# Opening schedule: filter, modulation and small filter-column loads rearranged across the queues

A Trainium2 kernel in raw Bass, reviewed for correctness before it was run.

## The reference

~~~python
import math
import jax, jax.numpy as jnp
from jax import lax
import numpy as np
D_MODEL = 1024
BATCH = 1
SEQ = 256
DEPTH = 2
GRID_W = 64
CTX_LEN = 256
EPS = 1e-6
N_MOD = 6
HEAD_DIM = 64
N_Q_HEADS = 8
N_KV_HEADS = 2
Q_PER_KV = N_Q_HEADS // N_KV_HEADS
WINDOW = 128
ATTN_BLOCK = 128
BAND = 3 * ATTN_BLOCK
ROPE_BASE = 10000.0
FNET_GROUPS = 4
FNET_GROUP_DIM = 128
FNET_WIDTH = FNET_GROUPS * FNET_GROUP_DIM
HYENA_WIDTH = 512
HYENA_ORDER = 2
SHORT_CONV = 3
FILTER_EMB = 33
FILTER_BANDS = (FILTER_EMB - 1) // 2
FILTER_HIDDEN = 64
DECAY_TARGET = 1e-2
FAST_DECAY_PCT = 0.3
SLOW_DECAY_PCT = 1.5
ATTN_WIDTH = N_Q_HEADS * HEAD_DIM
KV_WIDTH = N_KV_HEADS * HEAD_DIM
N_BRANCHES = 3
Q_OFF = 0
K_OFF = Q_OFF + ATTN_WIDTH
V_OFF = K_OFF + KV_WIDTH
F_OFF = V_OFF + KV_WIDTH
H_OFF = F_OFF + FNET_WIDTH
G_OFF = H_OFF + (HYENA_ORDER + 1) * HYENA_WIDTH
IN_WIDTH = G_OFF + N_BRANCHES * D_MODEL
N_EXPERTS = 16
N_GROUPS = 4
EXPERTS_PER_GROUP = N_EXPERTS // N_GROUPS
TOP_K = 2
EXPERT_FF = 1024
EXPERT_BLOCK = 128
kernel_name = 'hybrid_gated_attn_fnet_hyena_moe_dit'
def rms_norm(x, g):
    xf = x.astype(jnp.float32)
    y = xf * lax.rsqrt(jnp.mean(xf * xf, axis=-1, keepdims=True) + EPS)
    return (y * g.astype(jnp.float32)).astype(x.dtype)
def modulate(h, shift, scale):
    return h * (1 + scale) + shift
def axial_rope(x, rows, cols):
    n_freq = HEAD_DIM // 4
    freqs = ROPE_BASE ** (-jnp.arange(n_freq, dtype=jnp.float32) / n_freq)
    def rotate(xa, pos):
        ang = pos.astype(jnp.float32)[:, None] * freqs
        cos = jnp.cos(ang)[None, :, None, :]
        sin = jnp.sin(ang)[None, :, None, :]
        x1, x2 = xa[..., :n_freq], xa[..., n_freq:]
        return jnp.concatenate([x1 * cos - x2 * sin, x1 * sin + x2 * cos], axis=-1)
    half = HEAD_DIM // 2
    out = jnp.concatenate([rotate(x[..., :half], rows), rotate(x[..., half:], cols)], axis=-1)
    return out.astype(x.dtype)
def banded_attention(q, k, v, kc, vc, sink):
    bsz, n = q.shape[:2]
    nb = n // ATTN_BLOCK
    scale = HEAD_DIM ** -0.5
    qb = q.reshape(bsz, nb, ATTN_BLOCK, N_KV_HEADS, Q_PER_KV, HEAD_DIM)
    pad = ((0, 0), (ATTN_BLOCK, ATTN_BLOCK), (0, 0), (0, 0))
    def band(t):
        tb = jnp.pad(t, pad).reshape(bsz, nb + 2, ATTN_BLOCK, N_KV_HEADS, HEAD_DIM)
        return jnp.concatenate([tb[:, :-2], tb[:, 1:-1], tb[:, 2:]], axis=2)
    kb, vb = band(k), band(v)
    s_band = jnp.einsum('bnqhgd,bnkhd->bnhgqk', qb, kb).astype(jnp.float32) * scale
    qpos = jnp.arange(n, dtype=jnp.int32).reshape(nb, ATTN_BLOCK)
    kpos = (jnp.arange(nb, dtype=jnp.int32)[:, None] - 1) * ATTN_BLOCK + jnp.arange(BAND, dtype=jnp.int32)[None, :]
    kp = kpos[:, None, :]
    valid = (kp >= 0) & (kp < n) & (jnp.abs(kp - qpos[:, :, None]) <= WINDOW)
    s_band = jnp.where(valid[None, :, None, None], s_band, jnp.finfo(jnp.float32).min)
    s_ctx = jnp.einsum('bnqhgd,bchd->bnhgqc', qb, kc).astype(jnp.float32) * scale
    s_sink = jnp.broadcast_to(sink.astype(jnp.float32).reshape(1, 1, N_KV_HEADS, Q_PER_KV, 1, 1),
                              s_band.shape[:-1] + (1,))
    p = jax.nn.softmax(jnp.concatenate([s_band, s_ctx, s_sink], axis=-1), axis=-1)
    n_ctx = kc.shape[1]
    p_band = p[..., :BAND].astype(v.dtype)
    p_ctx = p[..., BAND:BAND + n_ctx].astype(v.dtype)
    o = jnp.einsum('bnhgqk,bnkhd->bnqhgd', p_band, vb) + jnp.einsum('bnhgqc,bchd->bnqhgd', p_ctx, vc)
    return o.reshape(bsz, n, ATTN_WIDTH)
def context_attention(q, kc, vc, sink):
    bsz, n = q.shape[:2]
    scale = HEAD_DIM ** -0.5
    qg = q.reshape(bsz, n, N_KV_HEADS, Q_PER_KV, HEAD_DIM)
    s = jnp.einsum('bqhgd,bkhd->bhgqk', qg, kc).astype(jnp.float32) * scale
    s_sink = jnp.broadcast_to(sink.astype(jnp.float32).reshape(1, N_KV_HEADS, Q_PER_KV, 1, 1), s.shape[:-1] + (1,))
    p = jax.nn.softmax(jnp.concatenate([s, s_sink], axis=-1), axis=-1)[..., :-1]
    o = jnp.einsum('bhgqk,bkhd->bqhgd', p.astype(vc.dtype), vc)
    return o.reshape(bsz, n, ATTN_WIDTH)
def fourier_mix(u):
    bsz, n, _ = u.shape
    ug = u.astype(jnp.float32).reshape(bsz, n, FNET_GROUPS, FNET_GROUP_DIM)
    y = jnp.fft.fft2(ug, axes=(1, 3), norm='ortho').real
    return y.reshape(bsz, n, FNET_WIDTH).astype(u.dtype)
def short_conv(u, w, b):
    up = jnp.pad(u, ((0, 0), (1, 1), (0, 0)))
    return up[:, :-2] * w[0] + up[:, 1:-1] * w[1] + up[:, 2:] * w[2] + b
def hyena_filters(n, w1, b1, freq, w2, b2, w3):
    pos = jnp.arange(n, dtype=jnp.float32)
    t = pos / max(n - 1, 1)
    omega = 2.0 * math.pi * pos / n
    bands = jnp.linspace(1e-4, FILTER_BANDS - 1, FILTER_BANDS, dtype=jnp.float32)
    feats = jnp.concatenate([t[:, None], jnp.cos(omega[:, None] * bands), -jnp.sin(omega[:, None] * bands)], axis=-1)
    h = jnp.sin(freq * (feats @ w1 + b1))
    h = jnp.sin(freq * (h @ w2 + b2))
    h = (h @ w3).reshape(n, HYENA_ORDER, 2, HYENA_WIDTH)
    deltas = jnp.abs(jnp.linspace(math.log(DECAY_TARGET) / SLOW_DECAY_PCT, math.log(DECAY_TARGET) / FAST_DECAY_PCT,
                                  HYENA_WIDTH, dtype=jnp.float32))
    h = h * jnp.exp(-t[:, None] * deltas)[:, None, None, :]
    fwd, bwd = h[:, :, 0], h[:, :, 1]
    k = jnp.concatenate([fwd, jnp.zeros_like(fwd[:1]), bwd[:0:-1]], axis=0)
    return k / jnp.sum(jnp.abs(k), axis=0, keepdims=True)
def fft_long_conv(u, k):
    n = u.shape[1]
    uf = jnp.fft.rfft(u, n=2 * n, axis=1)
    kf = jnp.fft.rfft(k, n=2 * n, axis=0)
    return jnp.fft.irfft(uf * kf[None], n=2 * n, axis=1)[:, :n]
def hyena_mix(u, conv_w, conv_b, filt, hyena_bias):
    n = u.shape[1]
    z = short_conv(u, conv_w, conv_b).astype(jnp.float32)
    v, x1, x2 = jnp.split(z, HYENA_ORDER + 1, axis=-1)
    k = hyena_filters(n, *filt)
    bias = hyena_bias.astype(jnp.float32)
    y = v
    for o, gate in enumerate((x1, x2)):
        y = gate * (fft_long_conv(y, k[:, o]) + y * bias[o])
    return y.astype(u.dtype)
def mix_tokens(p, kc, vc, pos, sink, conv_w, conv_b, filt, hyena_bias, w_ba, w_bf, w_bh, w_out):
    bsz, n, _ = p.shape
    q = p[..., Q_OFF:K_OFF].reshape(bsz, n, N_Q_HEADS, HEAD_DIM)
    if pos is None:
        ya = context_attention(q, kc, vc, sink)
    else:
        rows, cols = pos
        k = p[..., K_OFF:V_OFF].reshape(bsz, n, N_KV_HEADS, HEAD_DIM)
        v = p[..., V_OFF:F_OFF].reshape(bsz, n, N_KV_HEADS, HEAD_DIM)
        ya = banded_attention(axial_rope(q, rows, cols), axial_rope(k, rows, cols), v, kc, vc, sink)
    yf = fourier_mix(p[..., F_OFF:H_OFF])
    yh = hyena_mix(p[..., H_OFF:G_OFF], conv_w, conv_b, filt, hyena_bias)
    ga, gf, gh = jnp.split(jax.nn.sigmoid(p[..., G_OFF:]), N_BRANCHES, axis=-1)
    merged = ga * (ya @ w_ba) + gf * (yf @ w_bf) + gh * (yh @ w_bh)
    return merged @ w_out
def moe_ffn(h, w_router, b_router, w_gate, w_up, w_down):
    shape = h.shape
    tok = h.reshape(-1, D_MODEL)
    n_tok = tok.shape[0]
    aff = jax.nn.sigmoid((tok @ w_router).astype(jnp.float32))
    biased = (aff + b_router.astype(jnp.float32)).reshape(n_tok, N_GROUPS, EXPERTS_PER_GROUP)
    group_score = lax.top_k(biased, TOP_K)[0].sum(axis=-1)
    g_sel = jnp.argmax(group_score, axis=-1).astype(jnp.int32)
    in_group = jnp.take_along_axis(biased, g_sel[:, None, None], axis=1)[:, 0]
    e_idx = g_sel[:, None] * EXPERTS_PER_GROUP + lax.top_k(in_group, TOP_K)[1]
    w_sel = jnp.take_along_axis(aff, e_idx, axis=1)
    w_sel = w_sel / jnp.sum(w_sel, axis=-1, keepdims=True)
    n_asg = n_tok * TOP_K
    flat_e = e_idx.reshape(-1)
    flat_tok = jnp.repeat(jnp.arange(n_tok, dtype=jnp.int32), TOP_K)
    order = jnp.argsort(flat_e)
    se = flat_e[order]
    counts = jnp.bincount(flat_e, length=N_EXPERTS)
    padded = (counts + EXPERT_BLOCK - 1) // EXPERT_BLOCK * EXPERT_BLOCK
    pad_end = jnp.cumsum(padded)
    pad_start = pad_end - padded
    start = jnp.cumsum(counts) - counts
    dest = pad_start[se] + jnp.arange(n_asg, dtype=jnp.int32) - start[se]
    n_rows = -(-n_asg // EXPERT_BLOCK) * EXPERT_BLOCK + N_EXPERTS * EXPERT_BLOCK
    n_blk = n_rows // EXPERT_BLOCK
    row_tok = jnp.full((n_rows,), n_tok, jnp.int32).at[dest].set(flat_tok[order])
    row_w = jnp.zeros((n_rows,), jnp.float32).at[dest].set(w_sel.reshape(-1)[order])
    blk_expert = jnp.minimum(
        jnp.searchsorted(pad_end, jnp.arange(n_blk, dtype=pad_end.dtype) * EXPERT_BLOCK, side='right'),
        N_EXPERTS - 1)
    tok_pad = jnp.concatenate([tok, jnp.zeros((1, D_MODEL), tok.dtype)], axis=0)
    xs = tok_pad[row_tok].reshape(n_blk, EXPERT_BLOCK, D_MODEL)
    def expert_block(args):
        xb, e = args
        hb = jax.nn.silu(xb @ w_gate[e]) * (xb @ w_up[e])
        return hb @ w_down[e]
    ys = lax.map(expert_block, (xs, blk_expert)).reshape(n_rows, D_MODEL)
    out = jnp.zeros((n_tok + 1, D_MODEL), ys.dtype).at[row_tok].add(ys * row_w[:, None].astype(ys.dtype))
    return out[:n_tok].reshape(shape)
def setup_inputs(seed: int = 0) -> dict:
    key = jax.random.key(seed)
    ks = jax.random.split(key, 32)
    D = D_MODEL
    L = DEPTH
    def nrm(k, shape, scale):
        return scale * jax.random.normal(k, shape, jnp.float32)
    return {
        'x': nrm(ks[0], (BATCH, SEQ, D), 1.0),
        'c': nrm(ks[1], (BATCH, D), 1.0),
        'ctx': nrm(ks[2], (BATCH, CTX_LEN, D), 1.0),
        'c_ctx': nrm(ks[3], (D,), 1.0),
        'w_mod': nrm(ks[4], (L, D, N_MOD * D), 0.5 * D ** -0.5),
        'b_mod': nrm(ks[5], (L, N_MOD * D), 0.02),
        'norm_mix': 1.0 + nrm(ks[6], (L, D), 0.02),
        'norm_ffn': 1.0 + nrm(ks[7], (L, D), 0.02),
        'w_in': nrm(ks[8], (L, D, IN_WIDTH), D ** -0.5),
        'attn_sink': nrm(ks[9], (L, N_Q_HEADS), 0.5),
        'conv_w': nrm(ks[10], (L, SHORT_CONV, (HYENA_ORDER + 1) * HYENA_WIDTH), SHORT_CONV ** -0.5),
        'conv_b': nrm(ks[11], (L, (HYENA_ORDER + 1) * HYENA_WIDTH), 0.02),
        'filt_w1': nrm(ks[12], (L, FILTER_EMB, FILTER_HIDDEN), FILTER_EMB ** -0.5),
        'filt_b1': nrm(ks[13], (L, FILTER_HIDDEN), 0.02),
        'filt_freq': 1.0 + nrm(ks[14], (L, FILTER_HIDDEN), 0.02),
        'filt_w2': nrm(ks[15], (L, FILTER_HIDDEN, FILTER_HIDDEN), FILTER_HIDDEN ** -0.5),
        'filt_b2': nrm(ks[16], (L, FILTER_HIDDEN), 0.02),
        'filt_w3': nrm(ks[17], (L, FILTER_HIDDEN, HYENA_ORDER * 2 * HYENA_WIDTH), FILTER_HIDDEN ** -0.5),
        'hyena_bias': nrm(ks[18], (L, HYENA_ORDER, HYENA_WIDTH), 0.5),
        'w_branch_attn': nrm(ks[19], (L, ATTN_WIDTH, D), ATTN_WIDTH ** -0.5),
        'w_branch_fnet': nrm(ks[20], (L, FNET_WIDTH, D), FNET_WIDTH ** -0.5),
        'w_branch_hyena': nrm(ks[21], (L, HYENA_WIDTH, D), HYENA_WIDTH ** -0.5),
        'w_out': nrm(ks[22], (L, D, D), D ** -0.5),
        'w_router': nrm(ks[23], (D, N_EXPERTS), D ** -0.5),
        'b_router': nrm(ks[24], (N_EXPERTS,), 0.01),
        'w_exp_gate': nrm(ks[25], (L, N_EXPERTS, D, EXPERT_FF), D ** -0.5),
        'w_exp_up': nrm(ks[26], (L, N_EXPERTS, D, EXPERT_FF), D ** -0.5),
        'w_exp_down': nrm(ks[27], (L, N_EXPERTS, EXPERT_FF, D), EXPERT_FF ** -0.5),
        'norm_final': 1.0 + nrm(ks[28], (D,), 0.02),
    }
def reference(x, c, ctx, c_ctx, w_mod, b_mod, norm_mix, norm_ffn, w_in, attn_sink, conv_w, conv_b,
              filt_w1, filt_b1, filt_freq, filt_w2, filt_b2, filt_w3, hyena_bias,
              w_branch_attn, w_branch_fnet, w_branch_hyena, w_out,
              w_router, b_router, w_exp_gate, w_exp_up, w_exp_down, norm_final):
    bsz, n_lat, _ = x.shape
    n_ctx = ctx.shape[1]
    ROWS = n_lat // GRID_W
    rows = jnp.repeat(jnp.arange(ROWS, dtype=jnp.int32), GRID_W)
    cols = jnp.tile(jnp.arange(GRID_W, dtype=jnp.int32), ROWS)
    xl, xc = x, ctx
    silu_c = jax.nn.silu(c)
    silu_cc = jax.nn.silu(c_ctx)
    for l in range(DEPTH):
        last = l == DEPTH - 1
        mod_l = jnp.split(silu_c @ w_mod[l] + b_mod[l], N_MOD, axis=-1)
        mod_c = jnp.split(silu_cc @ w_mod[l] + b_mod[l], N_MOD, axis=-1)
        sh1, sc1, g1, sh2, sc2, g2 = [m[:, None, :] for m in mod_l]
        csh1, csc1, cg1, csh2, csc2, cg2 = mod_c
        filt = (filt_w1[l], filt_b1[l], filt_freq[l], filt_w2[l], filt_b2[l], filt_w3[l])
        mixer_weights = (attn_sink[l], conv_w[l], conv_b[l], filt, hyena_bias[l],
                         w_branch_attn[l], w_branch_fnet[l], w_branch_hyena[l], w_out[l])
        hl = modulate(rms_norm(xl, norm_mix[l]), sh1, sc1)
        hc = modulate(rms_norm(xc, norm_mix[l]), csh1, csc1)
        if last:
            kv_c = hc @ w_in[l][:, K_OFF:F_OFF]
        else:
            pc = hc @ w_in[l]
            kv_c = pc[..., K_OFF:F_OFF]
        kc = kv_c[..., :KV_WIDTH].reshape(bsz, n_ctx, N_KV_HEADS, HEAD_DIM)
        vc = kv_c[..., KV_WIDTH:].reshape(bsz, n_ctx, N_KV_HEADS, HEAD_DIM)
        pl = hl @ w_in[l]
        xl = xl + g1 * mix_tokens(pl, kc, vc, (rows, cols), *mixer_weights)
        if not last:
            xc = xc + cg1 * mix_tokens(pc, kc, vc, None, *mixer_weights)
        experts = (w_exp_gate[l], w_exp_up[l], w_exp_down[l])
        h2l = modulate(rms_norm(xl, norm_ffn[l]), sh2, sc2)
        xl = xl + g2 * moe_ffn(h2l, w_router, b_router, *experts)
        if not last:
            h2c = modulate(rms_norm(xc, norm_ffn[l]), csh2, csc2)
            xc = xc + cg2 * moe_ffn(h2c, w_router, b_router, *experts)
    return rms_norm(xl, norm_final)
_drawn_inputs = setup_inputs
def setup_inputs(seed=0):
    import zlib
    import numpy as np
    out = dict(_drawn_inputs(seed))
    spreads = {}
    factors = {'norm_mix': 2.902,
     'attn_sink': 64.0,
     'conv_b': 8.0,
     'filt_b1': 8.0,
     'filt_freq': 8.0,
     'filt_b2': 5.009,
     'norm_final': 7.356}
    for name, (base, spread) in spreads.items():
        noise = np.random.default_rng([zlib.crc32(name.encode()), seed]).standard_normal(out[name].shape)
        drawn = base * np.exp(spread * noise) if base else spread * noise
        out[name] = __import__('jax').numpy.asarray(drawn.astype(out[name].dtype))
    for name, factor in factors.items():
        out[name] = (out[name] * factor).astype(out[name].dtype)
    return out
~~~

## The kernel before

This version passed the check below.

Parts that the change does not touch are left out, as marked.

~~~python
from contextlib import ExitStack
import concourse.bass as bass
from concourse import mybir
F32 = mybir.dt.float32
F32R = mybir.dt.float32r
I32 = mybir.dt.int32
ALU = mybir.AluOpType
ACT = mybir.ActivationFunctionType
AX = mybir.AxisListType
P = 128
D = 1024
KB = D // P
SEQ = 256
DEPTH = 2
HD = 64
NH = 8
NKV = 2
NE = 16
EPS = 1e-6
HY = 512
CH = 512
SLOT = KB * CH
HALF = SLOT // 2
N_RAW, N_SPLIT = 6, 3
N_BANK = 7
MOD_BANK = 7
UNIT = 4 * CH
PER_EXPERT = 12
PER_LAYER = PER_EXPERT * NE
W_OFF = {"q": 0, "kv": 512, "f": 768, "v": 1280, "x1": 1792, "x2": 2304, "ga": 2816, "gf": 3840, "gh": 4864}
ROWS_PER_PART = 64
OVER_BLOCKS = [3, 1]
MAGIC = 12582912.0
TWO_PI = (6.28125, 0.0019350051879882812, 3.019915981956753e-07)
INV_2PI = 0.15915494309189535
PI = 3.1415925
C_ID, C_TRI, C_ONE = 0, 128, 256
C_DFT = 384
C_INV = C_DFT + 2 * 6 * P
C_ROPE = C_INV + 4 * SEQ
C_MASK = C_ROPE + 2 * 4 * HD
C_EXP = C_MASK + 2 * 512
C_END = C_EXP + 64
# ... lines 44 to 46 left out
def plan_jobs(l):
    T = tokens_of(l)
    S = list(range(len(T) // 2))
# ... lines 50 to 102 left out
        for half in range(2):
            job("dve", "mT", l, tb, half)
    for k in range(len(T) + 2):
        if k < len(T):
            for n in range(2):
                job("dve", "o", l, n, T[k])
        if 1 <= k <= len(T):
            for half in range(2):
                job("act", "hT", l, 1, T[k - 1], half)
        if k >= 2:
            job("act", "r", l, T[k - 2])
    job("dve", "cnt", l)
    job("dve", "tot", l)
    return out
def filter_jobs(l, g):
    taps = [[("f3", l, o, sign, tt) for sign in (1, 0) for tt in range(2)] for o in range(2)]
    spec = [[("fk", l, o, b) for b in range(5)] for o in range(2)]
    return [[("fl", l, 1)], [("fl", l, 2)], taps[0], [("fn", l, 0)], spec[0] + taps[1], [("fn", l, 1)], spec[1]][g]
GROUPS = [(l, part) for l in range(DEPTH) for part in range(3)]
SCALE_ROWS = [(2, 3), (), (0, 1)]
BIAS_LOADS = [4 + len(SCALE_ROWS[part]) for _, part in GROUPS]
UNITS_BEFORE = [0, KB, 5 * KB, 6 * KB]
RIDES = [{(br, "g", k): 1 for br in range(3) for k in range(8)}
         | {(br, "b", k): 1 for br in range(3) for k in (1, 3, 5)[:3 if br < 2 else 2]},
         {(k // 8, "g", k % 8): 1 for k in range(2, 24, 3)}]
OPENING = [("filter", 0, 0), ("unit", 0), ("unit", 1), ("filter", 0, 1), ("unit", 2), ("unit", 3), ("filter", 0, 2),
           ("filter", 0, 3), ("unit", 4), ("unit", 5), ("filter", 0, 4), ("unit", 6), ("unit", 7), ("group", 0),
           ("filter", 0, 5), ("filter", 0, 6)]
def hybrid_kernel(nc, A, out):
    jobs = []
    for kind, *what in OPENING:
        if kind == "filter":
            jobs += [(n, "dve") for n in filter_jobs(*what)]
    for l in range(DEPTH):
        for g in range(7 if l else 0):
            jobs += [(n, "dve") for n in filter_jobs(l, g)]
        jobs += plan_jobs(l)
    order = [n for n, _ in jobs]
    taker = dict(jobs)
    DONE = {n: i + 1 for i, n in enumerate(order)}
    TAKEN, seen = {}, {"act": 0, "dve": 0}
    for n in order:
        seen[taker[n]] += 1
        TAKEN[n] = seen[taker[n]]
    def w_in(l, name, n, cols):
        o = W_OFF[name] + n * CH
        return A["w_in"][l, :, o:o + cols].rearrange("(k p) n -> p k n", p=P)
    mix = []
    layer_start = []
    for l in range(DEPTH):
        layer_start.append(len(mix))
        last = tokens_of(l)[-1]
        for c in ("v", "x1", "x2", "q", "kv", "f"):
            mix.append((("in", l, c), w_in(l, c, 0, 256 if c == "kv" else CH), ("in", l, c, 3 if c == "kv" else last)))
        for br, (g, wb) in enumerate((("ga", "w_branch_attn"), ("gf", "w_branch_fnet"), ("gh", "w_branch_hyena"))):
            mix.append((("g", l, br, 0), w_in(l, g, 0, CH), ("g", l, br, 0, last)))
            mix.append((("g", l, br, 1), w_in(l, g, 1, CH), ("g", l, br, 1, last)))
# ... lines 160 to 174 left out
    SPLIT = [(key, last) for key, _, last in mix if key[0] in ("in", "g", "b", "o")]
    SPLIT_NO = {key: i for i, (key, _) in enumerate(SPLIT)}
    ctx = ExitStack()
    with ctx:
        def sb(name, shape, dt=F32):
            return ctx.enter_context(nc.sbuf_tensor(name, shape, dt))
        def sem(name):
            return ctx.enter_context(nc.semaphore(name))
        bank = [ctx.enter_context(nc.psum_tensor(f"bank{i}", [P, 512], F32)) for i in range(8)]
# ... lines 184 to 202 left out
        M = 3 * SLOT
# ... lines 204 to 234 left out
        PT = work[:, 2048:3072].rearrange("p (i k n) -> p i k n", i=2, k=4)
# ... lines 236 to 278 left out
        branch_hi = parts("branch_hi", [P, 4, 512], ring_at + 4 * (M + 4096))
        branch_lo = [parts(f"branch_lo{br}", [P, 4, 512], mixed_at + 4 * at) for br, at in enumerate((3072, 5120, 0))]
        mT_lo = parts("mT_lo", [P, 4, KB, P], ring_at + 4 * M)
        o_hi = parts("o_hi", [P, 4, 2 * CH], ring_at + 4 * (M + 8192))
# ... lines 283 to 287 left out
        fcols = sb("fcols", [P, 3 * DEPTH + 1])
        fcol = fcols[:, 0:3 * DEPTH].rearrange("p (l i) -> p l i", l=DEPTH)
        side = fcols[:, 3 * DEPTH:]
        stat = sb("stat", [P, 5, 4])
# ... lines 292 to 300 left out
        most = sb("most", [P, 1], I32)
        pace = fcol[:, 0, 0:2]
        idx_beyond = c_raw[:, 0, :].rearrange("p (i t) -> p i t", i=2).bitcast(I32)
        spec_dram = nc.dram_tensor("spec_dram", (DEPTH, P, 2 * 5 * HY), F32, kind="Internal").ap()
        x_dram = nc.dram_tensor("x_dram", (P * 2, D), F32, kind="Internal").ap()
        mod_dram = nc.dram_tensor("mod_dram", (DEPTH, 2, 6, D), F32, kind="Internal").ap()
        hp_dram = nc.dram_tensor("hp_dram", (DEPTH * 2, SEQ + 2, 3 * HY), F32, kind="Internal").ap()
        ys_dram = nc.dram_tensor("ys_dram", (P * NE, D), F32, kind="Internal").ap()
        ys_over = [nc.dram_tensor(f"ys_over{l}", (P * NE * OVER_BLOCKS[l], D), F32, kind="Internal").ap()
                   for l in range(DEPTH)]
        h2_of = [nc.dram_tensor(f"h2_dram{l}", (P * len(tokens_of(l)), D), F32, kind="Internal").ap() for l in range(DEPTH)]
        row_tok_of = [nc.dram_tensor(f"row_tok{l}", (P * ROWS_PER_PART, 1), I32, kind="Internal").ap()
# ... lines 313 to 331 left out
        ab_loaded = sem("ab_loaded")
        g_loaded = sem("g_loaded")
        squared = sem("squared")
        scaled = sem("scaled")
        var_ready = sem("var_ready")
        root_ready = sem("root_ready")
        rows_ready = sem("rows_ready")
        filt_loaded = [sem(f"filt_loaded{i}") for i in range(DEPTH)]
        taps_loaded = [sem(f"taps_loaded{i}") for i in range(DEPTH)]
        four_loaded = sem("four_loaded")
        bias_loaded = sem("bias_loaded")
        sin_in = sem("sin_in")
        spec_stored = [sem(f"spec_stored{i}") for i in range(2)]
        spec_loaded = sem("spec_loaded")
        x_loaded = sem("x_loaded")
        x_stored = sem("x_stored")
        split_hi = sem("split_hi")
        split_lo = sem("split_lo")
        split_used = sem("split_used")
        hT_high = sem("hT_high")
        mT_high = sem("mT_high")
        branch_high = sem("branch_high")
        branch_low = sem("branch_low")
        sin_out = sem("sin_out")
        abs_ready = sem("abs_ready")
        hid_ready = sem("hid_ready")
        diff_abs = sem("diff_abs")
        hp_stored = [sem(f"hp_stored{i}") for i in range(2)]
        max_ready = sem("max_ready")
        exp_done = sem("exp_done")
        sink_in = sem("sink_in")
        sink_exp = sem("sink_exp")
        ya_ready = sem("ya_ready")
        convw_loaded = [sem(f"convw_loaded{i}") for i in range(2)]
        stage_loaded = [sem(f"stage_loaded{i}") for i in range(2)]
        conv_done = sem("conv_done")
        spec_ready = sem("spec_ready")
        y_ready = sem("y_ready")
        merged_ready = sem("merged_ready")
        h2_stored = [sem(f"h2_stored{i}") for i in range(2)]
        aff_ready = sem("aff_ready")
        sel_ready = sem("sel_ready")
        idx_ready = sem("idx_ready")
        scattered = sem("scattered")
        idx_loaded = sem("idx_loaded")
        xs_loaded = [sem(f"xs_loaded{i}") for i in range(2)]
        xt_mm = sem("xt_mm")
        xt_hi = sem("xt_hi")
        xt_lo = sem("xt_lo")
        hi_done = sem("hi_done")
        lo_done = sem("lo_done")
        w_used = sem("w_used")
        silu_done = sem("silu_done")
# ... lines 385 to 400 left out
        T_BEFORE = [0, 4]
        SQUARES = [0, 4, 8, 12, 14]
        ROOTS = [0, 1, 5, 6, 8]
        ROWS_AT = {(0, 0): 0, (0, 1): 4, (1, 0): 8, (1, 1): 12}
        N_SMALL = 16 * 4
# ... lines 406 to 425 left out
        def quarter_w(l, name, e, q):
            rows = slice(2 * P * q, 2 * P * (q + 1))
            if isinstance(e, int):
                return A[name][l, e, rows, :].rearrange("(p k) n -> p (k n)", k=2)
            return A[name][l, bass.ds(e, 1), rows, :].rearrange("o (p k) n -> p (o k n)", k=2)
        def quarter(key, q):
            cols = 256 if key[0] == "in" and key[2] == "kv" else CH
            at = slot_at[key][0] * SLOT + q * 2 * cols
            return slice(at, at + 2 * cols), 2 * cols
        def high_of(key, q):
            return (o_hi if key[0] == "o" and key[2] == 1 else m_hi)[:, q, :]
        def raw(i):
            return ring[:, i * HALF:(i + 1) * HALF]
        EXPERT_CHUNKS = (("w_exp_gate", 0), ("w_exp_up", 0), ("w_exp_gate", 1), ("w_exp_up", 1),
                         ("w_exp_down", 0), ("w_exp_down", 1))
        EXPERT_W = ("w_exp_gate", "w_exp_up", "w_exp_down")
# ... lines 442 to 457 left out
            return ((w3[l][0:64, :, :], w[0]), (w3[l][64:128, :, :], w[1]),
                    (decay[l], A["k_decay"].rearrange("p (i n) -> p i n", i=3)[:, 0:2, :]))
        @block.sync
        def _(sp):
            owner = [None] * N_RAW
            def wait_place(i):
                if owner[i] is not None:
                    sp.wait_ge(owner[i][0], owner[i][1])
            def conv_weights(l, c):
                if c == 2:
                    sp.wait_ge(conv_done, 3 * T_BEFORE[l] + len(tokens_of(l)))
                w, loaded = conv_w[c % 2], convw_loaded[c % 2]
                sp.dma_start(w[:, 0:3, :], A["conv_w"][l, :, c * HY:(c + 1) * HY].partition_broadcast(P)).then_inc(loaded, 16)
                sp.dma_start(w[:, 3, :], A["conv_b"][l, c * HY:(c + 1) * HY].partition_broadcast(P)).then_inc(loaded, 16)
            def conv_rows(l, c, s):
                i = 3 * T_BEFORE[l] + c * len(tokens_of(l)) + 2 * s
                for b in range(2):
                    sp.wait_ge(hp_stored[b], 16 * (i // 2 + 1))
                for tt in range(2):
                    if i >= 2:
                        sp.wait_ge(conv_done, i - 1)
                    for j in range(3):
                        r = tt * P + j
                        sp.dma_start(stage[:, i % 2, j, :], hp_dram[2 * l + s, r:r + P, c * HY:(c + 1) * HY])\
                            .then_inc(stage_loaded[i % 2], 16)
                    i += 1
            for i, name in enumerate(("filt_b1", "filt_freq", "filt_b2")):
                for rows in (slice(0, 64), slice(64, P)):
                    sp.dma_start(fcol[rows, :, i], A[name].rearrange("l h -> h l")).then_inc(filt_loaded[0], 16)
            for dst, src in filter_weights(0):
                sp.dma_start(dst, src).then_inc(filt_loaded[0], 16)
            for u in range(KB):
                dst, loaded, _ = unit_at(u)
                sp.dma_start(dst, unit_src(u)).then_inc(loaded, 16)
                if u == 1:
                    for to, w in tap_weights(0):
                        sp.dma_start(to, w).then_inc(taps_loaded[0], 16)
                if u == 3:
                    sp.dma_start(const[:, :], A["k_const"]).then_inc(const_loaded, 16)
            owner[3] = (unit_used, 1)
            n = 0
            for l in range(DEPTH):
                until = layer_start[l + 1] if l + 1 < DEPTH else len(mix)
                while n < until:
                    key, src, last = mix[n]
                    s = slot_at[key][0]
                    if key[0] == "b":
                        dst = ring[:, s * SLOT:(s + 1) * SLOT].rearrange("p (k n) -> p k n", k=4)
                    else:
                        dst = slot(s, src.shape[-1])
                    k2 = src.shape[1] // 2
                    for half in range(2):
                        wait_place(2 * s + half)
                        part = slice(half * k2, (half + 1) * k2)
                        sp.dma_start(dst[:, part, :], src[:, part, :]).then_inc(slot_loaded[2 * s + half], 16)
                        owner[2 * s + half] = (mm_done, DONE[last])
# ... lines 514 to 559 left out
                with sp.If(busiest > P):
                    sp.wait_ge(w_used, (l + 1) * PER_LAYER)
                    def load_all(e, done):
                        if done is not None:
                            sp.wait_ge(o["d"], done)
                        for c, (name, half) in enumerate(EXPERT_CHUNKS):
                            sp.dma_start(slot(c), expert_w(l, name, e, half)).then_inc(o["w"], 16)
                    load_all(0, None)
# ... lines 568 to 580 left out
        def _(pool):
# ... lines 582 to 635 left out
            for l in range(DEPTH):
                T = tokens_of(l)
# ... lines 638 to 675 left out
                pool.dma_start(A_bc, rows_of(l, 4)).then_inc(ab_loaded, 16)
                for k, tb in enumerate(T):
                    if k == len(T) - 1:
                        pool.wait_ge(dve_took, TAKEN[("o", l, 1, T[-1])])
# ... lines 680 to 695 left out
                if l + 1 < DEPTH:
                    pool.wait_ge(dve_took, TAKEN[("tot", l)])
                    for dst, src in filter_weights(l + 1):
                        pool.dma_start(dst, src).then_inc(filt_loaded[l + 1], 16)
                    for dst, src in tap_weights(l + 1):
                        pool.dma_start(dst, src).then_inc(taps_loaded[l + 1], 16)
# ... lines 702 to 718 left out
                with pool.If(busiest > P):
# ... lines 720 to 736 left out
                    pool.wait_ge(o["pace"], 2 * m_over + 1)
                for k, tb in enumerate(T):
                    for i2, got in ((0, got_a), (1, got_b)):
                        pool.indirect_dma_start(got[:, k, :], None, ys_dram[:, :],
                                                bass.IndirectOffsetOnAxis(ap=idx_tok[:, i2, tb:tb + 1], axis=0),
                                                bounds_check=P * NE - 1, oob_is_err=False).then_inc(got_loaded[k], 16)
                with pool.If(busiest > P):
                    for k, tb in enumerate(T):
                        pool.wait_ge(got_loaded[k], 32 * (l + 1))
                        for i2, got in ((0, got_a), (1, got_b)):
                            pool.indirect_dma_start(got[:, k, :], None, ys_over[l][:, :],
                                                    bass.IndirectOffsetOnAxis(ap=idx_beyond[:, i2, tb:tb + 1], axis=0),
                                                    bounds_check=P * m_over - 1, oob_is_err=False).then_inc(o["got"], 16)
                    pool.wait_ge(o["got"], 32 * len(T))
                nc.gpsimd.tensor_tensor(pace, pace, pace, ALU.subtract).then_inc(got_ready, 1)
                pool.wait_ge(got_ready, l + 1)
                if l + 1 < DEPTH:
                    for tb in range(2):
                        pool.wait_ge(combined, tb + 1)
                        pool.dma_start(x_dram[tb * P:(tb + 1) * P, :], x[:, tb, :]).then_inc(x_stored, 16)
                    store_spectra(l + 1)
                    pool.wait_ge(x_stored, 32)
            pool.dma_start(final_w, A["norm_final"].partition_broadcast(P)).then_inc(final_loaded, 16)
            pool.wait_ge(final_loaded, 16)
        @block.scalar
        def _(act):
            took = [0]
            def take(name):
                assert taker[name] == "act" and TAKEN[name] == took[0] + 1, name
                took[0] += 1
                act.wait_ge(mm_done, DONE[name])
                return bank[(DONE[name] - 1) % N_BANK]
            act.dma_start(c_raw[:, 0, :], A["c"].rearrange("o (p k) -> p (o k)", p=P)).then_inc(c_loaded, 16)
            act.dma_start(c_raw[:, 1, :], A["c_ctx"].rearrange("(p k) -> p k", p=P)).then_inc(c_loaded, 16)
            act.wait_ge(c_loaded, 32)
            nc.scalar.activation(c_act[:, :, :], c_raw[:, :, :].rearrange("p s k -> p k s"), ACT.Silu).then_inc(c_ready, 1)
            def squares(ph, tbs, ready):
                for k, tb in enumerate(tbs):
                    ready(k)
                    dump = [hexp.rearrange("p i n -> p (i n)")] if ph == 2 else [hrow[:, i, :] for i in range(2)]
                    if k >= len(dump):
                        act.wait_ge(squared, SQUARES[ph] + k + 1 - len(dump))
                    nc.scalar.activation(dump[k % len(dump)], x[:, tb, :], ACT.Square,
                                         accum_out=stat[:, 0, k:k + 1]).then_inc(squared, 1)
            def square_of(ph, k, tb):
                out = h2row[k]
                nc.scalar.activation(out, x[:, tb, :], ACT.Square, accum_out=stat[:, 0, k:k + 1]).then_inc(squared, 1)
            def root(ph, at, nt, n=0):
                act.wait_ge(var_ready, ROOTS[ph] + n + 1)
                nc.scalar.activation(stat[:, 2, at:at + nt], stat[:, 1, at:at + nt], ACT.Sqrt).then_inc(root_ready, 1)
            def split_high(key):
                c = SPLIT_NO[key]
                s, v = slot_at[key]
                for q in range(4):
                    act.wait_ge(slot_loaded[2 * s + q // 2], v)
                    if c == 0:
                        act.wait_ge(unit_used, KB)
                    elif key[0] == "o" and key[2] == 1:
                        T = tokens_of(key[1])
                        act.wait_ge(dve_took, TAKEN[("b", key[1], 2, 1, T[min(q, len(T) - 1)])])
                    else:
# ... lines 798 to 818 left out
            def filter_step(l, g):
                if g < 2:
                    rows = slice(0, 64 if g == 0 else P)
                    act.wait_ge(sin_in, 2 * l + g + 1)
                    nc.scalar.activation(hid[rows, 2 + g, :], hid[rows, 0, :], ACT.Sin).then_inc(sin_out, 1)
                if g in (2, 4):
                    o = g // 4
# ... lines 826 to 830 left out
            for kind, *what in OPENING:
                if kind == "filter":
                    filter_step(*what)
                    if what == [0, 4]:
# ... lines 835 to 839 left out
            for l in range(DEPTH):
                T = tokens_of(l)
# ... lines 842 to 849 left out
                if l == 0:
                    act.wait_ge(spec_stored[0], 16)
                for c, name in enumerate(("v", "x1", "x2")):
                    ahead = split_high(("in", l, ("x1", "x2", "q")[c]))
                    for _ in range(3):
                        next(ahead)
                    for k, tb in enumerate(T):
                        if k == len(T) // 2:
                            next(ahead)
# ... lines 859 to 873 left out
                act.wait_ge(conv_done, 3 * T_BEFORE[l] + 2 * len(T))
                for k, tb in enumerate(T):
                    if k == len(T) // 2:
                        next(ahead)
# ... lines 878 to 954 left out
                for tb in T:
                    for half in range(2):
                        high_parts(l, tb, half, ("mT", l, tb, half), mT_high)
                    for _ in range(4 // len(T)):
                        next(ahead)
                for k, tb in enumerate(T):
                    act.wait_ge(dve_took, TAKEN[("o", l, 1, tb)])
                    square_of(2 * l + 1, k, tb)
# ... lines 963 to 1059 left out
                act.wait_ge(got_ready, l + 1)
                for k, tb in enumerate(T):
                    act.wait_ge(got_loaded[k], 32 * (l + 1))
                    nc.scalar.activation(got_a[:, k, :], got_a[:, k, :], ACT.Copy, scale=w_tok[:, 0, k:k + 1])\
# ... lines 1064 to 1067 left out
        def _(dve):
# ... lines 1069 to 1073 left out
                dve.wait_ge(dve_step, steps[0])
            def take(name):
                assert taker[name] == "dve" and TAKEN[name] == took[0] + 1, name
                took[0] += 1
                dve.wait_ge(mm_done, DONE[name])
                return bank[(DONE[name] - 1) % N_BANK]
            def TT(o, a, b, op):
                return nc.vector.tensor_tensor(o, a, b, op)
            def modulation(g):
                part = GROUPS[g][1]
                rows, scale = group_stage(g)
                dve.wait_ge(unit_used, KB * (g + 1))
                dve.wait_ge(mod_bias_loaded, 16 * sum(BIAS_LOADS[:g + 1]))
                for j in range(4):
                    at = slice(32 * j, 32 * j + 2)
                    ins = TT(rows[at, :], bank[MOD_BANK][at, :], rows[at, :], ALU.add)
                    if j in SCALE_ROWS[part]:
                        link(ins)
                        ins = nc.vector.scalar_tensor_tensor(out=rows[at, :], in0=rows[at, :], scalar=1.0,
                                                             in1=scale[at, :], op0=ALU.add, op1=ALU.mult)
                    ins.then_inc(mod_made, 1)
            def hidden_layer(l, n):
                rows = slice(0, 64 if n == 0 else P)
                b = take(("fl", l, n + 1))
                h0, h1 = hid[rows, 0, :], hid[rows, 1, :]
                if n == 0:
                    dve.wait_ge(filt_loaded[0], 160)
                    if l:
                        dve.wait_ge(filt_loaded[l], 64)
                nc.vector.tensor_scalar(h0, b[rows, 0:SEQ], fcol[rows, l, 2 * n:2 * n + 1], fcol[rows, l, 1:2],
                                        ALU.add, ALU.mult).then_inc(dve_took, 1)
                dve.wait_ge(dve_took, took[0])
                link(nc.vector.tensor_scalar(h1, h0, INV_2PI, MAGIC, ALU.mult, ALU.add))
                link(nc.vector.tensor_scalar(h1, h1, -MAGIC, None, ALU.add))
                for part in TWO_PI:
                    link(nc.vector.scalar_tensor_tensor(out=h0, in0=h1, scalar=-part, in1=h0, op0=ALU.mult,
                                                        op1=ALU.add))
                nc.vector.tensor_scalar(h0, h0, PI, -PI, ALU.min, ALU.max).then_inc(sin_in, 1)
                dve.wait_ge(sin_out, 2 * l + n + 1)
                if n:
                    link(nc.vector.memset(hid[64:P, 3, 0:1], 0.0))
                    nc.vector.tensor_scalar(hid[:, 2, :], hid[:, 3, :], side, None, ALU.mult).then_inc(hid_ready, 1)
            def taps(l, o):
                if o:
                    dve.wait_ge(mm_done, DONE[("fk", l, 0, 4)])
                else:
                    dve.wait_ge(taps_loaded[l], 48)
                for sign in (1, 0):
                    for tt in range(2):
                        b = take(("f3", l, o, sign, tt))
                        TT(filt_pm[l][:, sign, tt, :], b[:, :], decay[l][:, tt, :], ALU.mult).then_inc(dve_took, 1)
                        dve.wait_ge(dve_took, took[0])
                for tt in range(2):
                    dve.wait_ge(diff_abs, 4 * l + 2 * o + tt + 1)
                    most_of = filt_abs[l][:, tt, :]
# ... lines 1129 to 1152 left out
            def inverse_rms(ph, at, nt, n=0):
                cols = slice(at, at + nt)
                s0, s1, s2, s3, s4 = (stat[:, i, cols] for i in range(5))
                dve.wait_ge(squared, SQUARES[ph] + at + nt)
# ... lines 1157 to 1171 left out
            for kind, *what in OPENING:
                if kind == "filter":
                    filter_step(*what)
                elif kind == "group":
                    modulation(*what)
            dve.wait_ge(small_loaded, N_SMALL)
# ... lines 1178 to 1225 left out
            for l in range(DEPTH):
                T = tokens_of(l)
# ... lines 1228 to 1262 left out
                low = split_low(("in", l, "f"))
                for k, tb in enumerate(T):
                    b = take(("in", l, "q", tb))
                    if k == 0:
# ... lines 1267 to 1359 left out
                for br in range(3):
                    for q, _ in enumerate(split_low(("g", l, br, 1))):
                        if (l, br, q) == (0, 2, 1):
                            modulation(3)
                    w = nt * P
                    dve.wait_ge(branch_high, 3 * l + br + 1)
                    TT(branch_lo[br][:, :, 0:w], branch_T[br][:, :, 0:w], branch_hi[:, :, 0:w].bitcast(F32),
                       ALU.subtract).then_inc(branch_low, 1)
                    for q, _ in enumerate(split_low(("b", l, br))):
                        if (l, br, q) == (0, 1, 0):
                            modulation(2)
# ... lines 1371 to 1408 left out
                dve.wait_ge(x_loaded, (64, 80)[l])
                for k, tb in enumerate(T):
                    for n in range(2):
                        b = take(("o", l, n, tb))
# ... lines 1413 to 1522 left out
                def low_of(bk, hi, lo, half, par, made, out_sem, v):
                    dve.wait_ge(made, v)
                    part = slice(4 * half, 4 * half + 4)
                    TT(lo[:, par, part, :], bk[:, :].rearrange("p (k n) -> p k n", k=4),
                       hi[:, par, part, :].bitcast(F32), ALU.subtract).then_inc(out_sem, 1)
# ... lines 1528 to 1581 left out
                dve.wait_ge(got_ready, l + 1)
                for k, tb in enumerate(T):
                    dve.wait_ge(got_loaded[k], 32 * (l + 1))
                    dve.wait_ge(scaled, T_BEFORE[l] + k + 1)
# ... lines 1586 to 1599 left out
        def _(pe):
# ... lines 1601 to 1611 left out
            def turn(dst, src, n):
                for j in range(n):
                    ins = nc.tensor.transpose(dst[:, j * P:(j + 1) * P], src[:, j * P:(j + 1) * P], ident)
                return ins
            unit = [0]
            def modulation():
                u = unit[0]
                unit[0] += 1
                g, k = u // KB, u % KB
                src, loaded, v = unit_at(u)
# ... lines 1622 to 1629 left out
                                           tile_position=(0, 32 * j))
                ins.then_inc(unit_used, 1)
            def ride(l, br, kind, at):
                if (br, kind, at) in RIDES[l]:
                    modulation()
            def taps(l, o):
                pe.wait_ge(hid_ready, l + 1)
                pe.wait_ge(taps_loaded[l], 48)
                for sign in (1, 0):
                    for tt in range(2):
                        b = begin("f3", l, o, sign, tt)
                        mm(b[:, :], hid[:, 3 - sign, tt * P:(tt + 1) * P], w3[l][:, o, :], True, True).then_inc(mm_done, 1)
            def tap_norm(l, o):
                pe.wait_ge(abs_ready, 4 * l + 2 * o + 2)
                b = begin("fn", l, o)
                for tt in range(2):
                    ins = mm(b[:, :], ones, filt_abs[l][:, tt, :], tt == 0, tt == 1)
                ins.then_inc(mm_done, 1)
            def tap_spectra(l, o):
                for k, (blk, sign) in enumerate(((FR0, 0), (FR1, 0), (FIZ, 1), (FI1, 1), (FRN, 0))):
                    b = begin("fk", l, o, k)
                    for tt in range(2):
                        ins = mm(b[:, :], dft[:, tt, blk, :], filt_pm[l][:, sign, tt, :], tt == 0, tt == 1)
                    ins.then_inc(mm_done, 1)
            def filter_step(l, g):
                if g == 0:
                    pe.wait_ge(filt_loaded[l], 64 if l else 160)
                    b = begin("fl", l, 1)
                    mm(b[0:64, 0:SEQ], w1[l], feats[l], True, True).then_inc(mm_done, 1)
                elif g == 1:
                    pe.wait_ge(sin_out, 2 * l + 1)
                    b = begin("fl", l, 2)
                    mm(b[:, 0:SEQ], w2[l], hid[0:64, 2, :], True, True).then_inc(mm_done, 1)
                elif g == 2:
                    taps(l, 0)
                elif g in (3, 5):
                    if l == 0 and g == 3:
                        pe.wait_ge(const_loaded, 16)
                    tap_norm(l, g // 4)
                elif g == 4:
                    tap_spectra(l, 0)
                    taps(l, 1)
                else:
                    tap_spectra(l, 1)
            for kind, *what in OPENING:
                if kind == "unit":
                    modulation()
                elif kind == "filter":
                    filter_step(*what)
            pe.wait_ge(small_loaded, N_SMALL)
            for l in range(DEPTH):
                T = tokens_of(l)
                nt = len(T)
# ... lines 1683 to 1761 left out
                for i in range(len(heads) + 3):
                    if i < len(heads):
                        tb, h = heads[i]
                        g, j = h // 4, h % 4
                        keys = slice(0, 512) if tb < 2 else slice(256, 512)
                        b = begin("sc", l, tb, h)
                        mm(b[:, 0:keys.stop - keys.start], qT[g * HD:(g + 1) * HD, j, tb * P:(tb + 1) * P],
# ... lines 1769 to 1774 left out
                    if i >= 3:
# ... lines 1776 to 1779 left out
                        b = begin("pv", l, tb, h)
                        for n, k in enumerate(kb):
                            ins = mm(b[:, 0:HD], PT[:, (i - 3) % 2, n, :], vrow[:, k, g * HD:(g + 1) * HD], n == 0,
                                     n == len(kb) - 1)
# ... lines 1784 to 1788 left out
                for o in range(2):
# ... lines 1790 to 1797 left out
                    for s in range(nt // 2):
                        pe.wait_ge(spec_ready, 2 * T_BEFORE[l] + 2 * (o * (nt // 2) + s + 1))
                        for tt in range(2):
# ... lines 1801 to 1803 left out
                            ins.then_inc(mm_done, 1)
                for k, tb in enumerate(T):
                    pe.wait_ge(y_ready, 2 * T_BEFORE[l] + nt + k + 1)
                    b = begin("yhT", l, tb)
                    turn(b, z[:, tb, 0, :], 4).then_inc(mm_done, 1)
                pe.wait_ge(act_took, TAKEN[("yhT", l, T[-1])])
                for br in range(3):
# ... lines 1811 to 1813 left out
                    for n in range(2):
                        banks = [begin("b", l, br, n, tb) for tb in T]
                        for q in range(4):
# ... lines 1817 to 1829 left out
                            ride(l, br, "b", 4 * n + q)
                for k, tb in enumerate(T):
                    pe.wait_ge(merged_ready, 2 * T_BEFORE[l] + nt + k + 1)
                    for half in range(2):
# ... lines 1834 to 1883 left out
                def product(bk, hi, lo, e, p, par):
                    pe.wait_ge(lo_done, ready_at(e, p) + Wb)
                    i = position(e, p) % N_SPLIT
                    for k in range(2):
                        kk = 2 * (p % 4) + k
                        first = p % 4 == 0 and k == 0
                        for n in range(2):
                            cols = slice(k * D + n * CH, k * D + (n + 1) * CH)
                            mm(bk[n][:, :], hi[:, par, kk, :], w_hi[:, i, cols], first, False)
                            mm(bk[n][:, :], hi[:, par, kk, :], w_lo[:, i, cols], False, False)
                        for n in range(2):
                            cols = slice(k * D + n * CH, k * D + (n + 1) * CH)
                            ins = mm(bk[n][:, :], lo[:, par, kk, :], w_hi[:, i, cols], False, p % 4 == 3 and k == 1)
                    ins.then_inc(w_used, 1)
# ... lines 1898 to 1962 left out
_INS = ['x', 'c', 'ctx', 'c_ctx', 'w_mod', 'b_mod', 'norm_mix', 'norm_ffn', 'w_in', 'attn_sink', 'conv_w', 'conv_b',
        'filt_w1', 'filt_b1', 'filt_freq', 'filt_w2', 'filt_b2', 'filt_w3', 'hyena_bias', 'w_branch_attn',
        'w_branch_fnet', 'w_branch_hyena', 'w_out', 'w_router', 'b_router', 'w_exp_gate', 'w_exp_up', 'w_exp_down',
        'norm_final']
def _constants():
# ... lines 1968 to 1996 left out
    for half, pos in ((0, t // 64), (1, t % 64)):
        a = (pos.astype(f32)[:, None] * freqs).astype(f32).astype(np.float64)
        c = slice(32 * half, 32 * half + 32)
        rope[:, 2, c] = np.concatenate([np.cos(a), np.cos(a)], 1)
        rope[:, 3, c] = np.concatenate([-np.sin(a), np.sin(a)], 1)
# ... lines 2002 to 2006 left out
    const[:, C_EXP:C_END] = np.tile(np.arange(16), 4)[None]
# ... lines 2008 to 2028 left out
def kernel(**inputs):
# ... lines 2030 to 2035 left out
    for name in _INS:
        a = _np.ascontiguousarray(inputs[name])
        arrays[f"in_{name}_dram"] = a
        aps[name] = nc.dram_tensor(f"in_{name}_dram", a.shape, _mybir.dt.from_np(a.dtype), kind="ExternalInput").ap()
    for name, a in _constants().items():
        arrays[f"in_{name}_dram"] = a
        aps[name] = nc.dram_tensor(f"in_{name}_dram", a.shape, _mybir.dt.from_np(a.dtype), kind="ExternalInput").ap()
    out = nc.dram_tensor("out_0_dram", (1, SEQ, D), _mybir.dt.float32, kind="ExternalOutput").ap()
# ... lines 2044 to 2047 left out
~~~

## The change

The change shortens the start of the kernel. The six small loads of the filter biases and frequencies leave the sync queue, where they stood ahead of the filter matrices, and go out on the scalar queue under their own semaphore `fcol_loaded`. TensorE can then start the first filter matmul once the four matrix loads have landed, and VectorE waits only for the columns it reads. The last two modulation units and the first modulation group move ahead of filter step 4, so the layer-0 modulation rows are ready sooner.

~~~diff
--- before.py
+++ after.py
@@ -125,9 +125,9 @@
 RIDES = [{(br, "g", k): 1 for br in range(3) for k in range(8)}
          | {(br, "b", k): 1 for br in range(3) for k in (1, 3, 5)[:3 if br < 2 else 2]},
          {(k // 8, "g", k % 8): 1 for k in range(2, 24, 3)}]
 OPENING = [("filter", 0, 0), ("unit", 0), ("unit", 1), ("filter", 0, 1), ("unit", 2), ("unit", 3), ("filter", 0, 2),
-           ("filter", 0, 3), ("unit", 4), ("unit", 5), ("filter", 0, 4), ("unit", 6), ("unit", 7), ("group", 0),
+           ("filter", 0, 3), ("unit", 4), ("unit", 5), ("unit", 6), ("unit", 7), ("group", 0), ("filter", 0, 4),
            ("filter", 0, 5), ("filter", 0, 6)]
 def hybrid_kernel(nc, A, out):
     jobs = []
     for kind, *what in OPENING:
@@ -354,8 +354,9 @@
         branch_low = sem("branch_low")
         sin_out = sem("sin_out")
         abs_ready = sem("abs_ready")
         hid_ready = sem("hid_ready")
+        fcol_loaded = sem("fcol_loaded")
         diff_abs = sem("diff_abs")
         hp_stored = [sem(f"hp_stored{i}") for i in range(2)]
         max_ready = sem("max_ready")
         exp_done = sem("exp_done")
@@ -480,11 +481,8 @@
                         r = tt * P + j
                         sp.dma_start(stage[:, i % 2, j, :], hp_dram[2 * l + s, r:r + P, c * HY:(c + 1) * HY])\
                             .then_inc(stage_loaded[i % 2], 16)
                     i += 1
-            for i, name in enumerate(("filt_b1", "filt_freq", "filt_b2")):
-                for rows in (slice(0, 64), slice(64, P)):
-                    sp.dma_start(fcol[rows, :, i], A[name].rearrange("l h -> h l")).then_inc(filt_loaded[0], 16)
             for dst, src in filter_weights(0):
                 sp.dma_start(dst, src).then_inc(filt_loaded[0], 16)
             for u in range(KB):
                 dst, loaded, _ = unit_at(u)
@@ -767,8 +765,11 @@
                 act.wait_ge(mm_done, DONE[name])
                 return bank[(DONE[name] - 1) % N_BANK]
             act.dma_start(c_raw[:, 0, :], A["c"].rearrange("o (p k) -> p (o k)", p=P)).then_inc(c_loaded, 16)
             act.dma_start(c_raw[:, 1, :], A["c_ctx"].rearrange("(p k) -> p k", p=P)).then_inc(c_loaded, 16)
+            for i, name in enumerate(("filt_b1", "filt_freq", "filt_b2")):
+                for rows in (slice(0, 64), slice(64, P)):
+                    act.dma_start(fcol[rows, :, i], A[name].rearrange("l h -> h l")).then_inc(fcol_loaded, 16)
             act.wait_ge(c_loaded, 32)
             nc.scalar.activation(c_act[:, :, :], c_raw[:, :, :].rearrange("p s k -> p k s"), ACT.Silu).then_inc(c_ready, 1)
             def squares(ph, tbs, ready):
                 for k, tb in enumerate(tbs):
@@ -1096,11 +1097,9 @@
                 rows = slice(0, 64 if n == 0 else P)
                 b = take(("fl", l, n + 1))
                 h0, h1 = hid[rows, 0, :], hid[rows, 1, :]
                 if n == 0:
-                    dve.wait_ge(filt_loaded[0], 160)
-                    if l:
-                        dve.wait_ge(filt_loaded[l], 64)
+                    dve.wait_ge(fcol_loaded, 96)
                 nc.vector.tensor_scalar(h0, b[rows, 0:SEQ], fcol[rows, l, 2 * n:2 * n + 1], fcol[rows, l, 1:2],
                                         ALU.add, ALU.mult).then_inc(dve_took, 1)
                 dve.wait_ge(dve_took, took[0])
                 link(nc.vector.tensor_scalar(h1, h0, INV_2PI, MAGIC, ALU.mult, ALU.add))
@@ -1652,9 +1651,9 @@
                         ins = mm(b[:, :], dft[:, tt, blk, :], filt_pm[l][:, sign, tt, :], tt == 0, tt == 1)
                     ins.then_inc(mm_done, 1)
             def filter_step(l, g):
                 if g == 0:
-                    pe.wait_ge(filt_loaded[l], 64 if l else 160)
+                    pe.wait_ge(filt_loaded[l], 64)
                     b = begin("fl", l, 1)
                     mm(b[0:64, 0:SEQ], w1[l], feats[l], True, True).then_inc(mm_done, 1)
                 elif g == 1:
                     pe.wait_ge(sin_out, 2 * l + 1)
~~~

## The check

The check is the build for the chip, then a run in the instruction-level simulator with its race detector on. The run must end, and the outputs must be finite and agree with the reference within bounds. The ways it can end:

A. it passes
B. a data race: two accesses to the same memory (SBUF, PSUM or DRAM) that nothing orders, a PSUM bank conflict among them
C. a semaphore race: a wait that different increments can meet, or an increment or clear that is not ordered with a wait and can change what the wait sees
D. deadlock or hang: instructions wait on each other for ever, whether the build finds the cycle, the simulator stops, or the run times out
E. NaN or inf turns up in an output or on the way
F. wrong values: finite, but they differ from the reference by more than the check allows
G. a read of memory that was never written or still holds another tile's data, or an access out of bounds
H. the build refuses the kernel: no space, an operand or instruction that the hardware rules do not allow, or a check of the builder such as low-precision accumulation
I. the chip stops the program with an error

## The review, before the run

**Semaphore counts, the riskiest part.**
- Before, `filt_loaded[0]` took six column loads (96) and the loads of `filter_weights(0)`. The old wait of 160 fixes the latter at four DMAs, 64.
- After, only those four remain on it, and PE waits `filt_loaded[l], 64` for both layers. Layer 1 already waited for 64 from the same helper.
- `fcol_loaded` gets 3 names x 2 halves x 16 = 96. DVE waits for the full 96, so no subset of DMAs can satisfy it early. No other use is shown, and layer 1 passes at once because both layers' columns come in the same DMAs.
- A leftover wait for 160 in an unseen line would hang. Both visible ones are changed.

**Waits removed from DVE.**
- `hidden_layer` no longer waits on `filt_loaded`. It reads the bank through `take(("fl", l, n + 1))`, which waits on `mm_done`.
- PE reaches that increment only after `filt_loaded[l], 64`, so completion of the weight loads is inherited.
- The only DMA-written operand shown that PE does not cover is `fcol`. `dve.wait_ge(fcol_loaded, 96)` guards it before the first read at n == 0, and n == 1 follows in program order.

**`fcol` bytes.**
- The six DMAs write disjoint columns and partition halves, and cover all 128 rows for both layers.
- `pace` aliases `fcol[:, 0, 0:2]` and GpSimd rewrites it at the end of a layer. By then the chain fcol_loaded, DVE, `dve_took`, pool orders it. Layer 1 reads `fcol[:, 1, :]`, which are other bytes.

**Scalar queue.** The eight DMAs are issued before `act.wait_ge(c_loaded, 32)`. That wait counts only the two c loads, so `Silu` and `c_ready` do not depend on the new DMAs. The access patterns are unchanged, and the queue is hardware DGE like the sync queue.

**Job and bank numbering.** Only "filter" entries add jobs, and they stay in order 0 to 6. `DONE`, `TAKEN` and the bank rotation are therefore identical. The sequence is fl 1-2, f3 3-6, fn 7, fk 8-12, f3 13-16. The units accumulate in `MOD_BANK` 7, outside the rotation of seven.

**Deadlock around the move.**
- PE now runs units 4 to 7, then filter 4. SP issues all eight unit loads with no wait, and `const` goes out after unit 3.
- DVE runs `modulation(0)` before filter 4. It needs `unit_used` 8, which PE reaches with no result from filter 4, and bias loads 6 x 16 = 96.
- While DVE waits, PE can still reach unit 7: `fn` and everything before it have already been produced and taken.
- ACT ignores units and groups in the visible code, so its order is unchanged. Its `what == [0, 4]` block still follows its own filter step 4.
- The remaining concern is whether the pool issues the group-0 bias loads behind something from filter 4. Those lines are not shown. An opening load normally has no such wait.

**Reuse of memory, the least trusted place.**
- Before, `mod_made` also implied that filter 4 was finished, and `unit_used` 8 that PE's part of it was. They no longer do.
- Filter 4 still reads `hid`, `w3[0]`, `decay[0]` and `filt_pm[0]`. A consumer that overwrites one of these after only `mod_made` or `unit_used` would now race.
- Visible consumers are safe. `split_high` waits `unit_used, KB` only at `c == 0`; its visible calls come in ACT's layer loop, after its opening steps, and it writes split storage. SP's place 3 needs only unit 0.
- Pool loads of broadcast rows after the modulation store are the unseen case. Filters 5 and 6 already ran after group 0, so the visible structure lets filter storage and modulation outputs live together.

**Numerics and uninitialised data.** The operations and their inputs are the same. Only issue order and queue change.

One more semaphore is allocated. The hardware has 256, and the visible list leaves room.

A 80%, B 6%, C 2%, D 6%, E 1%, F 2%, G 1%, H 2%, I 0%.

Forecast: A.

## The result

The version passed the check. It also gave the right result on a Trainium2 chip.

## An earlier try

An earlier version of this change read memory that it had not written, or went out of bounds:

~~~text
RuntimeError: Attempt to read data for sbuf tensor fcols (id: 33) accessed memory that's partially uninitialized
~~~

From that version to this one:

~~~diff
--- before.py
+++ after.py
@@ -761,19 +761,19 @@
             took = [0]
             def take(name):
                 assert taker[name] == "act" and TAKEN[name] == took[0] + 1, name
                 took[0] += 1
                 act.wait_ge(mm_done, DONE[name])
                 return bank[(DONE[name] - 1) % N_BANK]
             act.dma_start(c_raw[:, 0, :], A["c"].rearrange("o (p k) -> p (o k)", p=P)).then_inc(c_loaded, 16)
             act.dma_start(c_raw[:, 1, :], A["c_ctx"].rearrange("(p k) -> p k", p=P)).then_inc(c_loaded, 16)
             for i, name in enumerate(("filt_b1", "filt_freq", "filt_b2")):
-                for rows in (slice(0, 64), slice(64, P))[:2 if i else 1]:
+                for rows in (slice(0, 64), slice(64, P)):
                     act.dma_start(fcol[rows, :, i], A[name].rearrange("l h -> h l")).then_inc(fcol_loaded, 16)
             act.wait_ge(c_loaded, 32)
             nc.scalar.activation(c_act[:, :, :], c_raw[:, :, :].rearrange("p s k -> p k s"), ACT.Silu).then_inc(c_ready, 1)
             def squares(ph, tbs, ready):
                 for k, tb in enumerate(tbs):
                     ready(k)
                     dump = [hexp.rearrange("p i n -> p (i n)")] if ph == 2 else [hrow[:, i, :] for i in range(2)]
                     if k >= len(dump):
                         act.wait_ge(squared, SQUARES[ph] + k + 1 - len(dump))
@@ -1092,19 +1092,19 @@
                         link(ins)
                         ins = nc.vector.scalar_tensor_tensor(out=rows[at, :], in0=rows[at, :], scalar=1.0,
                                                              in1=scale[at, :], op0=ALU.add, op1=ALU.mult)
                     ins.then_inc(mod_made, 1)
             def hidden_layer(l, n):
                 rows = slice(0, 64 if n == 0 else P)
                 b = take(("fl", l, n + 1))
                 h0, h1 = hid[rows, 0, :], hid[rows, 1, :]
                 if n == 0:
-                    dve.wait_ge(fcol_loaded, 80)
+                    dve.wait_ge(fcol_loaded, 96)
                 nc.vector.tensor_scalar(h0, b[rows, 0:SEQ], fcol[rows, l, 2 * n:2 * n + 1], fcol[rows, l, 1:2],
                                         ALU.add, ALU.mult).then_inc(dve_took, 1)
                 dve.wait_ge(dve_took, took[0])
                 link(nc.vector.tensor_scalar(h1, h0, INV_2PI, MAGIC, ALU.mult, ALU.add))
                 link(nc.vector.tensor_scalar(h1, h1, -MAGIC, None, ALU.add))
                 for part in TWO_PI:
                     link(nc.vector.scalar_tensor_tensor(out=h0, in0=h1, scalar=-part, in1=h0, op0=ALU.mult,
                                                         op1=ALU.add))
                 nc.vector.tensor_scalar(h0, h0, PI, -PI, ALU.min, ALU.max).then_inc(sin_in, 1)
~~~

## Which parts matter

Each of these was run through the same check:

- the change without its part at lines 484 to 486 (from `for i, name in enumerate(("filt_b1", "filt_freq", "filt_b2")):`) of the kernel before: failed with a data race ("RaceCondition: Single-core race (core 0) / WRITE(fcols) without proper synchronization with prior op WRITE(fcols) that updates filt_loaded0 to 16, but this WRITE only waited on filt_loaded0 >= 0. Both are SDMA packets (numbered per (queue, engine) ring, over the whole run, in the order their producers registered them): prior is packets on HWDGE queue of SP (qSPDynamicHW) engines 0,1,2,3,4,5,6,7,8,9,10,11,12,13,14,15 (#0 on engine 0); current is packets on HWDGE queue of Activation (qActDynamicHW) engines 0,1,2,3,4,5,6,7,8,9,10,11,12,13,14,15 (#2 on engin")
- the change without its part at lines 771 to 771 (from `act.wait_ge(c_loaded, 32)`) of the kernel before: deadlocked ("DeadlockException: Deadlock detected! / simulate(): machine quiescent with 51 timeline(s) still parked — deadlock: /   core 0 I-1440: parked on SemWait { wait: SyncWait { sync_type: semaphore, id: 145, ant_name: Some("sin_in"), wait_mode: sem_ge_imm, wait_value: Some(1), wait_reg: None }, receive_overhead_ns: 8 }")
- the change without its part at lines 1100 to 1102 (from `dve.wait_ge(filt_loaded[0], 160)`) of the kernel before: deadlocked ("DeadlockException: Deadlock detected! / simulate(): machine quiescent with 51 timeline(s) still parked — deadlock: /   core 0 I-1446: parked on SemWait { wait: SyncWait { sync_type: semaphore, id: 145, ant_name: Some("sin_in"), wait_mode: sem_ge_imm, wait_value: Some(1), wait_reg: None }, receive_overhead_ns: 8 }")

## Why

**The six column loads and their count.** In the passing version ACT issues three names times two row halves, so `fcol_loaded` ends at 6 x 16 = 96, and VectorE waits `dve.wait_ge(fcol_loaded, 96)` before its first read of `fcol`. The wait equals the whole total, so no subset can meet it. The Trainium skill's page "DMA: Bandwidth & Descriptors" says that a partial count does not tell which bytes have landed. A wait of 80 with six loads would be such a slip; not run.

**Every byte that is read must be written.** The earlier try skipped one load, rows 64 to 127 of `filt_b1`, and waited for 5 x 16 = 80. The count agreed with itself, yet the run stopped on a read of `fcols` that was "partially uninitialized". The first filter layer reads column 0 on rows 0 to 63 only (`rows = slice(0, 64 if n == 0 else P)`), and the second reads columns 1 and 2. The printed reader of the missing bytes is `pace = fcol[:, 0, 0:2]`, which GpSimd uses as an input on all 128 partitions in `nc.gpsimd.tensor_tensor(pace, pace, pace, ALU.subtract)`. The message names no instruction, so this reader is inferred. The two-line fix does settle which bytes were missing.

**Order between the columns and GpSimd.** VectorE waits for 96 in `hidden_layer`. Much later in its order it raises `dve_took` for `("o", l, 1, T[-1])`. Pool waits for that value before it reaches the `pace` instruction. The layer-1 columns, `fcol[:, 1, :]`, are not part of `pace`.

**One writer.** With the SP loads kept beside the new ones, the run ended in a data race: a WRITE of `fcols` on the Activation queue against a WRITE on the SP queue. Nothing orders the two sets of loads, so in this change the old ones had to go.

**Both ends of the count.** In the opening, VectorE takes `("fl", 0, 1)`, then waits for the columns, and only afterwards raises `sin_in`. ACT's filter step 0 waits for `sin_in` to reach 1. Two runs stopped there. Without the new ACT loads, nothing raises `fcol_loaded`, so VectorE cannot pass its wait. With the old `dve.wait_ge(filt_loaded[0], 160)` kept, only four loads, 64, raise that semaphore. In both, the parked `sin_in` wait that is printed is the follower; VectorE's earlier wait is the cause. PE's wait left at 160 would starve in the same way; not run.

**VectorE's dropped weight wait.** PE waits `filt_loaded[l], 64` before the matmul that raises `mm_done`, and `take(("fl", l, n + 1))` waits for that `mm_done`. The four weight loads are therefore ordered before VectorE as well.

**The moved opening entries.** Units and groups add no jobs, so `DONE`, `TAKEN` and the bank rotation stay as they were. VectorE's `modulation(0)` needs `unit_used` at 8 and 6 x 16 = 96 of bias loads. PE issues units 4 to 7 before filter 4, so PE owes nothing that stands behind VectorE's wait. `mod_made` no longer implies that VectorE has finished filter 4; the full run, with the race detector on, found no consumer that relied on it.

**What the evidence does not settle.** The reordering of `OPENING` and PE's changed wait were not left out on their own. No run shown measures whether the start became faster.

## On a chip

The version also gave the right result on a Trainium2 chip. Any gain in time remains open, since no timing is shown; the skill's DMA page says that issuing from several engines saves only the sequencer's issue time, because all DMAs share the same 16 DMA engines.

## The review in hindsight

The forecast of A was right. Two steps decided it: counting 64 and 96 against the loads that remain on each semaphore, and seeing that VectorE inherits the weight loads through PE and `take`. The remark that a leftover wait for 160 would hang was confirmed for VectorE's wait by a run.

There are two real gaps. The review says of `pace` that "GpSimd rewrites it", but the instruction also reads `pace` on all 128 partitions, as its repeated operand shows. That read makes the upper half of `filt_b1` necessary, and the earlier try failed on those missing bytes. The review noted that the loads "cover all 128 rows" without saying why this mattered.

It also did not trace `side`, the last column of `fcols`, which VectorE reads in the second filter layer after its direct weight wait was dropped. What writes it is in none of the printed lines. If it is one of the four weight loads, PE's wait covers it.

## What to carry to other kernels

When loads move to another queue and semaphore, recount the increments left on the old one and recheck every wait on it; a wait kept at a total that the remaining increments cannot reach hangs, and a load kept in both places races with its copy unless something orders the two. Before dropping a load as unneeded, look for every alias of its buffer, including an instruction that reads the bytes only to make a dependency. A matching count does not prove that all bytes which are read were written. In a deadlock, follow the printed waiter back to the earlier wait that starves it.
